# Conditioned block: causal attention, retention heads, routed experts and final norm

A Trainium2 kernel in raw Bass, and a series of changes to it. Each change is traced through the code, then its result is given.

The kernel runs one conditioned layer over 256 tokens, with each engine's program written by hand and ordered by semaphores. The sync engine streams weight chunks into a ring of six slots; the tensor engine consumes them and counts them in `chunk_used`. Within the attention and retention loops it also forms conditioning rows, which the scalar engine copies into one of two halves of `ada_row` and stores to `rows_dram`, counting finished stores per half in `row_stored`. After those loops the rows are read back as gates and modulation, a second norm is taken with `Square` sums, and tokens are routed by one-hot matmuls. An expert loop then computes the gated hidden layer, turns it with the tensor engine, and adds the weighted answers into `xs`.

## The inputs

The reference program's inputs, by name, type and shape:

~~~text
x: float32 [1, 256, 2048]
c: float32 [1, 2048]
w_ada: float32 [1, 2048, 12288]
b_ada: float32 [1, 12288]
norm_mix_w: float32 [1, 2048]
w_in: float32 [1, 2048, 7168]
ret_norm_w: float32 [1, 1024]
w_out: float32 [1, 2048, 2048]
norm_ffn_w: float32 [1, 2048]
w_group: float32 [1, 2048, 4]
b_group: float32 [1, 4]
w_router: float32 [1, 4, 2048, 8]
b_router: float32 [1, 4, 8]
w1: float32 [1, 32, 2048, 512]
w3: float32 [1, 32, 2048, 512]
w2: float32 [1, 32, 512, 2048]
norm_final_w: float32 [2048]
~~~

## The kernel

This version passes the check below. Parts that the changes do not touch are left out, as marked.

~~~python
from contextlib import ExitStack
import concourse.bass as bass
from concourse import mybir
F32 = mybir.dt.float32
I32 = mybir.dt.int32
ALU = mybir.AluOpType
ACT = mybir.ActivationFunctionType
AX = mybir.AxisListType.X
P = 128
D = 2048
T = 256
NB = T // P
K16 = D // P
HEADS, DH = 8, 128
PAIRS = HEADS // 2
RHEADS, DR = 4, 256
CW = 256
SECT = D // CW
E, DE = 32, 512
GROUPS, EPG = 4, 8
K4 = DE // P
CAP = 64
OVER = (2 * T - 1) // CAP
SLOTS = 2 * T + CAP
RING = 6
CH = 4096
EPS = 1e-6
ROUTE_AT, ROUTE = 2816, 1280
TRI = 384
# ... lines 30 to 33 left out
def build(nc, x, c, w_ada, b_ada, norm_mix_w, w_in, ret_norm_w, w_out, norm_ffn_w, w_group, b_group,
          w_router, b_router, w1, w3, w2, norm_final_w, attn_bias, decay, rows_dram, out):
    ctx = ExitStack()
    with ctx:
        def sb(name, shape, dt=F32):
            return ctx.enter_context(nc.sbuf_tensor(name, shape, dt))
        def sem(name):
            return ctx.enter_context(nc.semaphore(name))
# ... lines 42 to 80 left out
        def small(n, rows=P):
            used[0] += n
            assert used[0] <= ROUTE
            return buf_a[0:rows, ROUTE_AT + used[0] - n:ROUTE_AT + used[0]]
# ... lines 85 to 111 left out
        def part(n):
            at[0] += n
            return buf_g[:, at[0] - n:at[0]]
# ... lines 115 to 139 left out
        banks = [ctx.enter_context(nc.psum_tensor(f"bank{i}", [P, 512], F32)) for i in range(8)]
# ... lines 141 to 232 left out
        def slot_cols(n):
            return ring[:, n % RING, :].rearrange("p (k n) -> p k n", k=K16)
        def slot_512(n):
            return ring[:, n % RING, :].rearrange("p (k n) -> p k n", n=512)
        def slot_w2(n):
            return ring[:, n % RING, :].rearrange("p (k n) -> p k n", n=D)
        def wait(eng, s, value):
            if isinstance(value, int) and value <= 0:
                return
            eng.wait_ge(s, value)
        def await_chunk(eng, n, turns=0):
            eng.wait_ge(arrived[n % RING], (turns + n // RING + 1) * 16)
        block = ctx.enter_context(nc.Block())
        @block.sync
        def _(sp):
            def load(n, turns, dst, src):
                wait(sp, chunk_used, turns * RING + (n - RING + 1))
                sp.dma_start(dst, src).then_inc(arrived[n % RING], 16)
            def ada(n, turns, a):
                load(n, turns, slot_cols(n), ada_v[:, :, bass.ds(a * CW, CW)])
            def win(n, turns, col):
                load(n, turns, slot_cols(n), win_v[:, :, bass.ds(col, CW)])
            def expert(n0, turns, e):
                for hf in range(2):
                    for m in range(2):
                        n = n0 + 2 * hf + m
                        load(n, turns, slot_512(n), w13_v[m][:, e, 8 * hf:8 * hf + 8, :].rearrange("p o k n -> p (o k) n"))
                for hf in range(2):
                    n = n0 + 4 + hf
                    load(n, turns, slot_w2(n), w2_v[:, e, 2 * hf:2 * hf + 2, :].rearrange("p o k n -> p (o k) n"))
# ... lines 263 to 285 left out
            with sp.Fori(0, RHEADS // 2) as i:
                for r in range(2):
# ... lines 288 to 291 left out
                    ada(n + 8, i * 3, 2 * SECT + 3 * PAIRS + 5 * r + 4 + i * 10)
            for cc in range(4):
                for hf in range(2):
                    n = C_0 + 2 * cc + hf
                    load(n, 0, slot_512(n), wout_v[:, 8 * hf:8 * hf + 8, cc * 512:(cc + 1) * 512])
            with sp.Fori(0, E) as e:
                expert(D_0, e, bass.ds(e, 1))
# ... lines 299 to 312 left out
        def _(pool):
            nc.gpsimd.memset(c_pad[:], 0.0).then_inc(consts_made, 1)
            nc.gpsimd.memset(ones[:], 1.0).then_inc(consts_made, 1)
            pool.wait_ge(consts_made, 2)
            nc.gpsimd.affine_select(out=ident[:], in_=ones[:], compare_op=ALU.is_equal, fill=0.0, base=0,
                                    pattern=[[-1, P]], channel_multiplier=1).then_inc(consts_made, 1)
            nc.gpsimd.affine_select(out=before[:], in_=ones[:], compare_op=ALU.is_gt, fill=0.0, base=0,
                                    pattern=[[1, P]], channel_multiplier=-1).then_inc(consts_made, 1)
            nc.gpsimd.iota(rev8[:], pattern=[[-1, 8]], base=8, channel_multiplier=0,
                           allow_small_or_imprecise_dtypes=True).then_inc(consts_made, 1)
            nc.gpsimd.iota(e256[:, 0, :], pattern=[[256, E]], base=0, channel_multiplier=0,
                           allow_small_or_imprecise_dtypes=True).then_inc(consts_made, 1)
            nc.gpsimd.iota(key_tab[:, 0:E], pattern=[[256, E]], base=0, channel_multiplier=0,
                           allow_small_or_imprecise_dtypes=True).then_inc(consts_made, 1)
            for hf in range(2):
                pool.wait_ge(consts_made, 7 + hf)
                nc.gpsimd.iota(lane[CAP * hf:CAP * (hf + 1), :], pattern=[[0, 1]], base=0, channel_multiplier=1,
                               allow_small_or_imprecise_dtypes=True).then_inc(consts_made, 1)
            pool.wait_ge(consts_made, 9)
            pool.wait_ge(x1_piece, 4 * NB)
            nc.gpsimd.iota(iota_s, pattern=[[1, 512]], base=0, channel_multiplier=0,
                           allow_small_or_imprecise_dtypes=True).then_inc(iota_ready, 1)
            pool.wait_ge(sq_done, NB + 4 * NB)
            nc.gpsimd.memset(xgT[:, :, 2 * T:SLOTS], 0.0).then_inc(iota_ready, 1)
        @block.tensor
        def _(pe):
            mm = nc.tensor.matmul
            def turn_group(g):
                bank = turn_ps[g % 4]
                for j in range(4):
                    last = nc.tensor.transpose(bank[:, j * P:(j + 1) * P], xn_k[:, j % 2, 2 * g + j // 2, :],
                                               ident[:])
                last.then_inc(turned, 1)
            def ada(n, turns, par, copied):
                await_chunk(pe, n, turns)
                wait(pe, ada_copied, copied)
                w = slot_cols(n)
                for k in range(K16):
                    g = 32 * (k % 4)
                    last = mm(ada_ps[par][g:g + 32, 0:CW], c_pad[:, k, :], w[:, k, :],
                              start=k < 4, stop=k >= K16 - 4)
                last.then_inc(chunk_used, 1)
            def proj_T(n, turns, bank):
                await_chunk(pe, n, turns)
                w = slot_cols(n)
                for h in range(2):
                    for k in range(K16):
                        last = mm(bank[:, h * T:(h + 1) * T], w[:, k, h * P:(h + 1) * P], xnT[:, k, :],
                                  start=k == 0, stop=k == K16 - 1)
                last.then_inc(chunk_used, 1)
            def proj(n, turns, bank):
                await_chunk(pe, n, turns)
                w = slot_cols(n)
                for b in range(NB):
                    for k in range(K16):
                        last = mm(bank[:, b * CW:(b + 1) * CW], xnT[:, k, b * P:(b + 1) * P], w[:, k, :],
                                  start=k == 0, stop=k == K16 - 1)
                last.then_inc(chunk_used, 1)
# ... lines 371 to 382 left out
            for s, rows in enumerate((buf_m, buf_r)):
                rows_k = rows[:, :].rearrange("p (q k) -> p k q", k=K16)
                for k in range(K16):
                    last = mm(sc_ps[:, s * K16 + k:s * K16 + k + 1], rows_k[:, k, :], ones[:, 0:1],
                              start=True, stop=True)
            last.then_inc(cols_made, 1)
            pe.wait_ge(mod_dve, 1)
            pe.wait_ge(mod_act, 1)
            with pe.Fori(0, PAIRS) as i:
# ... lines 392 to 398 left out
                for h, bank in enumerate((sc_ps, sc2_ps)):
                    mm(bank[:, 0:P], qT[:, h, 0:P], kT[:, h, 0:P], start=True, stop=True)
                    mm(bank[:, P:TRI], qT[:, h, P:T], kT[:, h, :], start=True, stop=True).then_inc(scored, 1)
                proj(B1_0 + 4, i, proj_ps[0])
                ada(B1_0 + 5, i, 0, i * 3 + a0 + 1)
                pe.wait_ge(probs_ready, i + 1)
                for h, bank in enumerate((tr_ps, sc2_ps)):
                    for j in range(3):
                        last = nc.tensor.transpose(bank[:, j * P:(j + 1) * P], pp[:, h, j * P:(j + 1) * P], ident[:])
                    last.then_inc(probs_turned, 1)
                pe.wait_ge(p0_out, i * 2 + 2)
                for h, bank in enumerate((pv_ps, tr_ps)):
                    pe.wait_ge((pT0_ready, pT1_ready)[h], i + 1)
                    v = vv[:, :, h * DH:(h + 1) * DH]
                    mm(bank[:, 0:P], v[:, 0, :], ppT[:, h, 0:P], start=True, stop=True)
                    mm(bank[:, P:T], v[:, 0, :], ppT[:, h, P:T], start=True, stop=False)
                    mm(bank[:, P:T], v[:, 1, :], ppT[:, h, T:TRI], start=False, stop=True).then_inc(pv_done, 1)
                pe.wait_ge(mix_dve, i + 1)
                pe.wait_ge(mix_act, i + 1)
            with pe.Fori(0, RHEADS // 2) as i:
                for r in range(2):
# ... lines 420 to 435 left out
                    pe.wait_ge(p0_out, head * 2 + (2 * PAIRS + 2))
                    mm(pv_ps[:, 0:T], scoreT[:, 0:P], vv[:, 0, :], start=True, stop=True)
                    mm(pv_ps[:, T:512], scoreT[:, P:T], vv[:, 0, :], start=True, stop=False)
                    mm(pv_ps[:, T:512], scoreT[:, T:TRI], vv[:, 1, :], start=False, stop=True).then_inc(ret_pv, 1)
                    proj(n + 6, t3, proj_ps[1])
                    ada(n + 7, t3, 1, i * 10 + (a0 + 2))
                    ada(n + 8, t3, 0, i * 10 + (a0 + 3))
                    pe.wait_ge(ret_y, head + 1)
                    for j in range(4):
                        last = nc.tensor.transpose(tr_ps[:, j * P:(j + 1) * P], yy[:, j % 2, (j // 2) * P:(j // 2 + 1) * P],
                                                   ident[:])
                    last.then_inc(ret_turned, 1)
            pe.wait_ge(ret_mix, RHEADS)
            pe.wait_ge(ada_copied, 6 * SECT)
            for cc in range(4):
                wait(pe, x1_piece, NB * (cc - 1))
                for hf in range(2):
                    n = C_0 + 2 * cc + hf
                    await_chunk(pe, n)
                    w = slot_512(n)
                    for b in range(NB):
                        for k in range(8):
                            last = mm(out_ps[cc % 2][b][:, :], mixT[:, 8 * hf + k, b * P:(b + 1) * P], w[:, k, :],
                                      start=hf == 0 and k == 0, stop=hf == 1 and k == 7)
                    last.then_inc(chunk_used, 1)
                if cc == 0:
                    pe.wait_ge(gate_rows, 32)
                    for q in range(4):
                        mm(turn_ps[q][:, :], ones[0:5, :], buf_r[0:5, q * 512:(q + 1) * 512],
                           start=True, stop=True).then_inc(gm_ps, 1)
            pe.wait_ge(xn_ready, 2)
            pe.wait_ge(gm_ready, 4)
            for g in range(8):
                wait(pe, evac_dve if g % 2 == 0 else evac_act, 4 + (g - 4) // 2 + 1 if g >= 4 else 0)
                turn_group(g)
            pe.wait_ge(gatef_rows, 32)
            for q in range(2):
                for half in range(2):
                    last = mm(ada_ps[q][CAP * half:CAP * (half + 1), :], ones[0:5, 0:CAP],
                              buf_r[0:5, half * 1024 + q * 512:half * 1024 + (q + 1) * 512], start=True, stop=True)
                last.then_inc(gf_ps, 1)
            pe.wait_ge(evac_dve, 8)
            pe.wait_ge(evac_act, 8)
            for b in range(NB):
                for k in range(K16):
                    last = mm(proj_ps[0][:, b * 36:(b + 1) * 36], xnT[:, k, b * P:(b + 1) * P], w_route[:, k, :],
                              start=k == 0, stop=k == K16 - 1)
            last.then_inc(logits_ps, 1)
            pe.wait_ge(picks, 1)
            pe.wait_ge(gf_ready, 2)
            cps = proj_ps[1]
            mm(cps[:, 0:E], ones[:], both[:, 0, :], start=True, stop=False)
            mm(cps[:, 0:E], ones[:], both[:, 1, :], start=False, stop=True)
            mm(cps[:, E:2 * E], before[:], both[:, 0, :], start=True, stop=True)
            mm(cps[:, 2 * E:3 * E], ones[:], both[:, 0, :], start=True, stop=False)
            mm(cps[:, 2 * E:3 * E], before[:], both[:, 1, :], start=False, stop=True)
            mm(ada_ps[0][0:E, 0:1], both[:, 0, :], ones[:, 0:1], start=True, stop=False)
            mm(ada_ps[0][0:E, 0:1], both[:, 1, :], ones[:, 0:1], start=False, stop=True).then_inc(counts_ps, 1)
            pe.wait_ge(counts_sb, 1)
            mm(ada_ps[1][:, 0:E], cnt_rep[:, 0, :], before[0:E, 0:E], start=True, stop=True)
            mm(ada_ps[1][:, E:2 * E], cnt_rep[:, 1, :], before[0:E, 0:E], start=True, stop=True).then_inc(starts_ps, 1)
            pe.wait_ge(onehot_ready, 1)
            for k in range(K16):
                if k >= 4:
                    wait(pe, evac_dve if k % 2 == 0 else evac_act, 8 + (k - 4) // 2 + 1)
                for b in range(NB):
                    last = mm(turn_ps[k % 4][:, :], xn_k[:, b, k, :], onehot[:, b, :], start=b == 0, stop=b == 1)
                last.then_inc(gathered, 1)
            pe.wait_ge(diag_ready, 1)
            for b in range(NB):
                last = mm(proj_ps[b][:, :], ones[:], diag[:, b], start=True, stop=True)
            last.then_inc(keys_ps, 1)
            def hidden(n):
                pe.wait_ge(xe_ready, n + 1)
                for hf in range(2):
                    for m in range(2):
                        await_chunk(pe, D_0 + 2 * hf + m, n)
                    w = [slot_512(D_0 + 2 * hf + m) for m in range(2)]
                    for k in range(8):
                        for m in range(2):
                            last = mm(h_ps[CAP * m:CAP * (m + 1), :], xe[:, 8 * hf + k, :], w[m][:, k, :],
                                      start=hf == 0 and k == 0, stop=hf == 1 and k == 7)
                            if k == 7:
                                last.then_inc(chunk_used, 1)
            def turn_hidden(n):
                pe.wait_ge(g_ready, n + 1)
                g_k = gg[0:CAP, :].rearrange("p (q k) -> p k q", k=K4)
                for k in range(K4):
                    last = mm(gt_ps[:, k * CAP:(k + 1) * CAP], g_k[:, k, :], ident[0:CAP, 0:CAP],
                              start=True, stop=True)
                last.then_inc(gT_ps, 1)
            def outputs(n, yg_free):
                pe.wait_ge(gT_ready, n + 1)
                wait(pe, yg_ready, yg_free)
                for hf in range(2):
                    await_chunk(pe, D_0 + 4 + hf, n)
                    w = slot_w2(D_0 + 4 + hf)
                    for k in range(2):
                        for q in range(2):
                            for half in range(2):
                                col = half * 1024 + q * 512
                                last = mm(y_ps[q][CAP * half:CAP * (half + 1), :], ggT[:, 2 * hf + k, :],
                                          w[:, k, col:col + 512], start=hf == 0 and k == 0, stop=hf == 1 and k == 1)
                    last.then_inc(chunk_used, 1)
            def add_up(n):
                pe.wait_ge(comb_ready, n + 1)
                for j in range(4):
                    b, q = j // 2, j % 2
                    if j >= 2:
                        pe.wait_ge(added, n * 4 + (j - 1))
                    for half in range(2):
                        rows = slice(CAP * half, CAP * (half + 1))
                        last = mm(add_ps[2 * (j % 2) + half][:, :], comb[rows, b * P:(b + 1) * P],
                                  yg[rows, q * 512:(q + 1) * 512], start=True, stop=True)
                    last.then_inc(add_done, 1)
            pe.wait_ge(keys_ready, 1)
            pe.wait_ge(evac_dve, 16)
            pe.wait_ge(evac_act, 16)
            hidden(0)
            turn_hidden(0)
            outputs(0, 0)
            with pe.Fori(1, E) as n:
                hidden(n)
                add_up(n - 1)
                turn_hidden(n)
                outputs(n, n)
            add_up(E - 1)
            pe.wait_ge(tables_ready, 1)
            items = pe.value_load(n_over[0:1, 0:1], min_val=0, max_val=OVER)
            with pe.Fori(0, OVER) as t:
                with pe.If(t < items):
                    n = t + E
                    hidden(n)
                    turn_hidden(n)
                    outputs(n, n)
                    add_up(n)
                pe.end_ifs()
        @block.scalar
        def _(act):
            act.wait_ge(small_in, 16)
            act.wait_ge(consts_made, 1)
            nc.scalar.activation(c_pad[:, :, 0], c_col[:], ACT.Silu).then_inc(c_ready, 1)
            act.wait_ge(x_in, 16)
            for b in range(NB):
                nc.scalar.activation(xn[:, b, :], xs[:, b, :], ACT.Square,
                                     accum_out=sumsq[:, b, 0:1]).then_inc(sq_done, 1)
            act.wait_ge(ms_done, 1)
            nc.scalar.activation(rt[:], ms[:], ACT.Sqrt).then_inc(rt_done, 1)
            for g in range(1, 8, 2):
                act.wait_ge(turned, g + 1)
                nc.scalar.copy(xnT[:, 2 * g:2 * g + 2, :].rearrange("p k t -> p (k t)"),
                               turn_ps[g % 4][:, :]).then_inc(evac_act, 1)
            for n in range(N_A):
                act.wait_ge(chunk_used, n + 1)
                rows = buf_m if n < SECT else buf_r
                nc.scalar.copy(rows[:, (n % SECT) * CW:(n % SECT + 1) * CW],
                               ada_ps[n % 2][:, 0:CW]).then_inc(ada_copied, 1)
            act.wait_ge(col_ready, 1)
            for k in range(1, K16, 2):
                last = nc.scalar.activation(xnT[:, k, :], xnT[:, k, :], ACT.Identity, bias=shift[:, k:k + 1],
                                            scale=scale[:, k:k + 1])
            last.then_inc(mod_act, 1)
            def ada_row_out(used, par, stored_before, copied, a):
                act.wait_ge(chunk_used, used)
                if stored_before is not None:
                    act.wait_ge(row_stored[par], stored_before)
                nc.scalar.copy(ada_row[:, par, :], ada_ps[par][:, 0:CW]).then_inc(ada_copied, 1)
                act.wait_ge(ada_copied, copied)
                act.dma_start(rows_dram[:, bass.ds(a * CW, CW)], ada_row[0:P:32, par, :]).then_inc(row_stored[par], 16)
            def attention_rows(i, m, par, before_):
                ada_row_out(i * 6 + (B1_0 + 2 * m + 2), par, before_, i * 3 + (2 * SECT + m + 1),
                            i * 3 + (2 * SECT + m))
            with act.Fori(0, PAIRS) as i:
                attention_rows(i, 0, 0, None)
                act.wait_ge(chunk_used, i * 6 + (B1_0 + 3))
                nc.scalar.copy(kT.rearrange("p h t -> p (h t)"), proj_ps[1][:, :]).then_inc(p1_out, 1)
                attention_rows(i, 1, 1, None)
                act.wait_ge(max_ready, i + 1)
                for h in range(2):
                    for b, (lo, hi) in enumerate(((0, P), (P, TRI))):
                        nc.scalar.activation(pp[:, h, lo:hi], pp[:, h, lo:hi], ACT.Exp, bias=smax[:, b, h:h + 1],
                                             accum_out=ssum[:, b, h:h + 1]).then_inc(exp_done, 1)
                attention_rows(i, 2, 0, i * 32 + 16)
                act.wait_ge(probs_turned, i * 2 + 2)
                nc.scalar.copy(ppT[:, 1, :], sc2_ps[:, 0:TRI]).then_inc(pT1_ready, 1)
                act.wait_ge(pv_done, i * 2 + 2)
                nc.scalar.copy(mixT[:, bass.ds(i * 2 + 1, 1), :], tr_ps[:, 0:T].rearrange("p (o t) -> p o t", o=1)
                               ).then_inc(mix_act, 1)
                act.wait_ge(row_stored[0], i * 32 + 32)
                act.wait_ge(row_stored[1], i * 16 + 16)
            def retention_rows(i, r, m, par, before_):
                a = 2 * SECT + 3 * PAIRS + 5 * r + m
                ada_row_out(i * 18 + (B2_0 + 9 * r + (2 * m + 2 if m < 4 else 9)), par, before_, i * 10 + (a + 1), i * 10 + a)
            with act.Fori(0, RHEADS // 2) as i:
                for r in range(2):
                    s0, s1 = 16 * (2 * PAIRS + 3 * r), 16 * (PAIRS + 2 * r)
                    head = i * 2 + r
                    retention_rows(i, r, 0, 0, None)
                    act.wait_ge(chunk_used, i * 18 + (B2_0 + 9 * r + 3))
                    nc.scalar.copy(kT.rearrange("p h t -> p (h t)"), proj_ps[1][:, :]).then_inc(p1_out, 1)
                    retention_rows(i, r, 1, 1, None)
                    retention_rows(i, r, 2, 0, i * 96 + (s0 + 16))
                    act.wait_ge(ret_pv, head + 1)
                    for b in range(NB):
                        nc.scalar.activation(junk[:, b * DR:(b + 1) * DR], pv_ps[:, b * DR:(b + 1) * DR], ACT.Square,
                                             accum_out=sumsq[:, b, 0:1]).then_inc(ret_sq, 1)
                    act.wait_ge(ret_ms, head + 1)
                    nc.scalar.activation(rt[:], ms[:], ACT.Sqrt).then_inc(ret_rt, 1)
                    act.wait_ge(chunk_used, i * 18 + (B2_0 + 9 * r + 7))
                    nc.scalar.activation(sg.rearrange("p b n -> p (b n)"), proj_ps[1][:, :], ACT.Silu).then_inc(p1_out, 1)
                    retention_rows(i, r, 3, 1, i * 64 + (s1 + 16))
                    retention_rows(i, r, 4, 0, i * 96 + (s0 + 32))
                    act.wait_ge(row_stored[0], i * 96 + (s0 + 48))
                    act.wait_ge(row_stored[1], i * 64 + (s1 + 32))
            act.wait_ge(row_stored[0], 16 * (2 * PAIRS + 3 * RHEADS))
            act.wait_ge(row_stored[1], 16 * (PAIRS + 2 * RHEADS))
            act.wait_ge(cols_made, 1)
            act.dma_start(buf_r[0:4, :], rows_dram[:, 2 * D:3 * D]).then_inc(gate_rows, 16)
            act.dma_start(buf_r[4:5, :], b_ada[:, 2 * D:3 * D]).then_inc(gate_rows, 16)
            for s in range(2):
                act.dma_start(mod_raw[:, :, s, :], rows_dram[:, (3 + s) * D:(4 + s) * D].rearrange(
                    "r (p k) -> p r k", k=K16)).then_inc(mod2_in, 16)
            for q in range(4):
                act.wait_ge(gm_ps, q + 1)
                nc.scalar.copy(buf_m[:, q * 512:(q + 1) * 512], turn_ps[q][:, :]).then_inc(gm_ready, 1)
            act.dma_start(buf_r[0:4, :], rows_dram[:, 5 * D:6 * D]).then_inc(gatef_rows, 16)
            act.dma_start(buf_r[4:5, :], b_ada[:, 5 * D:6 * D]).then_inc(gatef_rows, 16)
            for cc in range(4):
                for b in range(NB):
                    act.wait_ge(x1_piece, NB * cc + b + 1)
                    act.wait_ge(sq_done, NB + NB * cc + b)
                    nc.scalar.activation(junk, xs[:, b, cc * 512:(cc + 1) * 512], ACT.Square,
                                         accum_out=sumsq[:, b, cc:cc + 1]).then_inc(sq_done, 1)
            act.wait_ge(ms_done, 2)
            nc.scalar.activation(rt[:], ms[:], ACT.Sqrt).then_inc(rt_done, 1)
            act.wait_ge(col_ready, 2)
            for g in range(1, 8, 2):
                act.wait_ge(turned, 8 + g + 1)
                for j in range(2):
                    k = 2 * g + j
                    last = nc.scalar.activation(xnT[:, k, :], turn_ps[g % 4][:, j * T:(j + 1) * T], ACT.Identity,
                                                bias=shift[:, k:k + 1], scale=scale[:, k:k + 1])
                last.then_inc(evac_act, 1)
            for q in range(2):
                act.wait_ge(gf_ps, q + 1)
                nc.scalar.copy(gate_f[:, q * 512:(q + 1) * 512], ada_ps[q][:, :]).then_inc(gf_ready, 1)
            for j in range(2):
                act.wait_ge(route_exp_in, j + 1)
                nc.scalar.activation(exp_out[j], exp_in[j], ACT.Exp).then_inc(route_exp, 1)
            act.wait_ge(iota_ready, 2)
            for k in range(1, K16, 2):
                act.wait_ge(gathered, k + 1)
                nc.scalar.activation(xgT[:, k, 0:2 * T], turn_ps[k % 4][:, :], ACT.Identity, bias=shift[:, k:k + 1],
                                     scale=scale[:, k:k + 1]).then_inc(evac_act, 1)
            act.wait_ge(keys_ps, 1)
            act.dma_start(buf_r[:], norm_final_w.partition_broadcast(P)).then_inc(final_w_in, 16)
            def expert_act(n):
                act.wait_ge(chunk_used, n * 6 + (D_0 + 4))
                nc.scalar.activation(sil[0:CAP, :], h_ps[0:CAP, :], ACT.Silu).then_inc(sil_ready, 1)
                act.wait_ge(gT_ps, n + 1)
                nc.scalar.copy(ggT.rearrange("p k s -> p (k s)"), gt_ps[:, 0:K4 * CAP]).then_inc(gT_ready, 1)
            with act.Fori(0, E) as n:
                expert_act(n)
            act.wait_ge(tables_ready, 1)
            items = act.value_load(n_over[0:1, 0:1], min_val=0, max_val=OVER)
            with act.Fori(0, OVER) as t:
                with act.If(t < items):
                    expert_act(t + E)
                act.end_ifs()
            act.wait_ge(ms_done, 3)
            nc.scalar.activation(rt[:], ms[:], ACT.Sqrt).then_inc(rt_done, 1)
        @block.vector
        def _(dve):
            v = nc.vector
            steps = [0]
            def step(ins):
                steps[0] += 1
                ins.then_inc(dve_step, 1)
                dve.wait_ge(dve_step, steps[0])
            def inverse_rms(nth, parts):
                if parts > 1:
                    step(v.tensor_reduce(ms[:], sumsq[:, :, 0:parts], AX, ALU.add))
                    src = ms[:]
                else:
                    src = sumsq[:, :, 0]
                v.tensor_scalar(ms[:], src, 1.0 / D, EPS, ALU.mult, ALU.add).then_inc(ms_done, 1)
                dve.wait_ge(rt_done, nth)
                step(v.reciprocal(rinv[:], rt[:]))
            dve.wait_ge(sq_done, NB)
            inverse_rms(1, 1)
            for b in range(NB):
                last = v.tensor_scalar(xn[:, b, :], xs[:, b, :], rinv[:, b:b + 1], None, ALU.mult)
            last.then_inc(xn_ready, 1)
            for g in range(0, 8, 2):
# ... lines 730 to 744 left out
            with dve.Fori(0, PAIRS) as i:
# ... lines 746 to 755 left out
                dve.wait_ge(logits, i * 4 + 4)
                v.tensor_scalar(smax[:], smax[:], -1.0, None, ALU.mult).then_inc(max_ready, 1)
                dve.wait_ge(exp_done, i * 4 + 4)
                v.reciprocal(sinv[:], ssum[:]).then_inc(ret_step, 1)
                dve.wait_ge(ret_step, i + 1)
                for h in range(2):
                    for b, (lo, hi) in enumerate(((0, P), (P, TRI))):
                        last = v.tensor_scalar(pp[:, h, lo:hi], pp[:, h, lo:hi], sinv[:, b, h:h + 1], None, ALU.mult)
                last.then_inc(probs_ready, 1)
                dve.wait_ge(chunk_used, i * 6 + (B1_0 + 5))
# ... lines 766 to 771 left out
            with dve.Fori(0, RHEADS // 2) as i:
                for r in range(2):
# ... lines 774 to 787 left out
                    for b in range(NB):
                        v.tensor_scalar(yy[:, b, :], pv_ps[:, b * DR:(b + 1) * DR], rinv[:, b:b + 1], None,
                                        ALU.mult).then_inc(ret_step, 1)
                    dve.wait_ge(ret_step, head * 3 + (PAIRS + 3))
# ... lines 792 to 794 left out
                    for j in range(2):
                        last = v.tensor_scalar(mixT[:, bass.ds(head * 2 + (HEADS + j), 1), :],
                                               tr_ps[:, j * T:(j + 1) * T].rearrange("p (o t) -> p o t", o=1),
                                               ret_w[:, bass.ds(head * 2 + j, 1)], None, ALU.mult)
                    last.then_inc(ret_mix, 1)
            tmp = yy.rearrange("p b n -> p (b n)")
            tmps = [tmp, sg.rearrange("p b n -> p (b n)")]
            for cc in range(4):
                dve.wait_ge(chunk_used, C_0 + 2 * cc + 2)
                dve.wait_ge(gm_ready, cc + 1)
                for b in range(NB):
                    step(v.tensor_tensor(tmps[b], out_ps[cc % 2][b][:, :], buf_m[:, cc * 512:(cc + 1) * 512], ALU.mult))
                    piece = xs[:, b, cc * 512:(cc + 1) * 512]
                    v.tensor_tensor(piece, piece, tmps[b], ALU.add).then_inc(x1_piece, 1)
            dve.wait_ge(mod2_in, 32)
# ... lines 810 to 814 left out
            dve.wait_ge(col_ready, 2)
            dve.wait_ge(sq_done, NB + 4 * NB)
            inverse_rms(2, 4)
            for b in range(NB):
                last = v.tensor_scalar(xn[:, b, :], xs[:, b, :], rinv[:, b:b + 1], None, ALU.mult)
            last.then_inc(xn_ready, 1)
            for g in range(0, 8, 2):
# ... lines 822 to 827 left out
            def wide(a, n):
                return a.rearrange("p (b o) -> p b o", o=1).to_broadcast([P, NB, n])
            def const(a, n):
                return a.rearrange("p (o n) -> p o n", o=1).to_broadcast([P, NB, n])
            def pick(values, rev, best, eq, top, onehot_):
                n = values.shape[2]
                step(v.tensor_reduce(best, values, AX, ALU.max))
                step(v.tensor_tensor(eq, values, wide(best, n), ALU.is_equal))
                step(v.tensor_tensor(eq, eq, const(rev, n), ALU.mult))
                step(v.tensor_reduce(top, eq, AX, ALU.max))
                step(v.tensor_tensor(onehot_, const(rev, n), wide(top, n), ALU.is_equal))
# ... lines 839 to 865 left out
            dve.wait_ge(route_exp, 2)
            step(v.tensor_scalar(w_tok[:, 1, :], exp_out[1], 1.0, None, ALU.add))
            step(v.tensor_tensor(w_tok[:, 1, :], w_tok[:, 1, :], gsum, ALU.mult))
            step(v.reciprocal(w_tok[:, 0, :], w_tok[:, 1, :]))
# ... lines 870 to 872 left out
            step(v.tensor_copy(cnt_col[:, 0:1], ada_ps[0][0:E, 0:1]))
            step(v.tensor_scalar(cnt_col[:, 1:2], cnt_col[:, 0:1], float(CAP), None, ALU.is_gt))
            for j in range(2, 4):
                step(v.scalar_tensor_tensor(out=cnt_col[:, 1:2], in0=cnt_col[:, 0:1], scalar=float(CAP * j),
                                            in1=cnt_col[:, 1:2], op0=ALU.is_gt, op1=ALU.add))
            v.tensor_copy(cnt_rep, cnt_col.rearrange("p (q o) -> p q o", o=1).to_broadcast([E, 2, P])).then_inc(counts_sb, 1)
# ... lines 879 to 889 left out
            for b in range(NB):
                step(v.tensor_scalar(onehot[:, b, :], iota_s, slot_key[:, 0, 0, b:b + 1], None, ALU.is_equal))
                last = v.scalar_tensor_tensor(out=onehot[:, b, :], in0=iota_s, scalar=slot_key[:, 0, 1, b:b + 1],
                                              in1=onehot[:, b, :], op0=ALU.is_equal, op1=ALU.add)
            last.then_inc(onehot_ready, 1)
            for b in range(NB):
                for q in range(4):
                    s = slot_key[:, 1, q, b:b + 1] if q < 2 else w_tok[:, q - 2, b:b + 1]
                    last = v.tensor_scalar(diag[:, b, q, :], ident[:], s, None, ALU.mult)
            last.then_inc(diag_ready, 1)
            dve.wait_ge(iota_ready, 2)
# ... lines 901 to 931 left out
            def fetch(n):
                dve.wait_ge(chunk_used, n * 6 + (D_0 - 2))
                s = dve.value_load(start_tab[0:1, bass.ds(n, 1)], min_val=0, max_val=2 * T)
                v.tensor_copy(xe, xgT[:, :, bass.ds(s, CAP)]).then_inc(xe_ready, 1)
            def gate_answers(n):
                dve.wait_ge(chunk_used, n * 6 + (D_0 + 6))
                for q in range(2):
                    last = v.tensor_tensor(yg[:, q * 512:(q + 1) * 512], y_ps[q][:, :], gate_f[:, q * 512:(q + 1) * 512],
                                           ALU.mult)
                last.then_inc(yg_ready, 1)
            def weights_of(n):
                v.tensor_tensor(key_col[:], lane[:], key_tab[:, bass.ds(n, 1)], ALU.add).then_inc(comb_step, 1)
                dve.wait_ge(comb_step, n * 3 + 1)
                v.scalar_tensor_tensor(out=comb, in0=keys[:, 0, :], scalar=key_col[:, 0:1], in1=keys[:, 2, :],
                                       op0=ALU.is_equal, op1=ALU.mult).then_inc(comb_step, 1)
                v.scalar_tensor_tensor(out=comb2, in0=keys[:, 1, :], scalar=key_col[:, 0:1], in1=keys[:, 3, :],
                                       op0=ALU.is_equal, op1=ALU.mult).then_inc(comb_step, 1)
                dve.wait_ge(comb_step, n * 3 + 3)
                dve.wait_ge(yg_ready, n + 1)
                v.tensor_tensor(comb, comb, comb2, ALU.add).then_inc(comb_ready, 1)
            def gated(n):
                dve.wait_ge(sil_ready, n + 1)
                v.tensor_tensor(gg[0:CAP, :], sil[0:CAP, :], h_ps[CAP:2 * CAP, :], ALU.mult).then_inc(g_ready, 1)
            def add_answers(n):
                for j in range(4):
                    b, q = j // 2, j % 2
                    dve.wait_ge(add_done, n * 4 + (j + 1))
                    for half in range(2):
                        col = half * 1024 + q * 512
                        piece = xs[:, b, col:col + 512]
                        last = v.tensor_tensor(piece, piece, add_ps[2 * (j % 2) + half][:, :], ALU.add)
                    last.then_inc(added, 1)
# ... lines 964 to 1015 left out
_INS = ["x", "c", "w_ada", "b_ada", "norm_mix_w", "w_in", "ret_norm_w", "w_out", "norm_ffn_w", "w_group",
        "b_group", "w_router", "b_router", "w1", "w3", "w2", "norm_final_w"]
def kernel(**inputs):
    import numpy as np
    import concourse.bacc as bacc
    from concourse.bass_utils import run_bass_kernel_spmd as run
    nc = bacc.Bacc("TRN2", target_bir_lowering=False, num_devices=1)
    arrays = {f"in_{n}": np.ascontiguousarray(inputs[n]) for n in _INS}
    arrays["attn_bias"], arrays["decay"] = masks()
    args = [nc.dram_tensor(n, a.shape, mybir.dt.from_np(a.dtype), kind="ExternalInput").ap() for n, a in arrays.items()]
    rows_dram = nc.dram_tensor("ada_rows", [4, 6 * D], F32, kind="Internal").ap()
    out = nc.dram_tensor("out", [1, T, D], F32, kind="ExternalOutput").ap()
    build(nc, *args, rows_dram, out)
    return run(nc, [arrays], core_ids=[0]).results[0]["out"]
~~~

## The check

Each version is built for the chip and then run in the instruction-level simulator with its race detector on. The run must end, and the outputs must be finite and agree with the reference within bounds. A version can fail by a data race (a PSUM bank conflict among them), a semaphore race, a deadlock, NaN or inf, wrong values, a read of memory that it has not written, or a refusal by the build. The simulator fills memory that was never written with NaN and refuses most reads of bytes that still belong to an earlier tile.

## Change 1, to the kernel above

~~~diff
--- before.py
+++ after.py
@@ -621,8 +621,6 @@
                 act.wait_ge(pv_done, i * 2 + 2)
                 nc.scalar.copy(mixT[:, bass.ds(i * 2 + 1, 1), :], tr_ps[:, 0:T].rearrange("p (o t) -> p o t", o=1)
                                ).then_inc(mix_act, 1)
-                act.wait_ge(row_stored[0], i * 32 + 32)
-                act.wait_ge(row_stored[1], i * 16 + 16)
             def retention_rows(i, r, m, par, before_):
                 a = 2 * SECT + 3 * PAIRS + 5 * r + m
                 ada_row_out(i * 18 + (B2_0 + 9 * r + (2 * m + 2 if m < 4 else 9)), par, before_, i * 10 + (a + 1), i * 10 + a)
~~~

The change removes the two `row_stored` waits that close each turn of the scalar engine's attention loop. Two things are to be checked: whether every store that reads a half of `ada_row` has finished before a later `ada_row_out` copies into that half, and whether each remaining `row_stored` wait reaches its value only when the stores it stands for have all landed.

`attention_rows` stores twice per turn from half 0 of `ada_row` (m = 0 and m = 2) and once from half 1 (m = 1). Each store adds 16 to `row_stored[par]`. Inside a turn only m = 2 carries a wait, `i * 32 + 16`; m = 0 and m = 1 pass `None`.

On turn 0 the scalar engine waits for 16, copies the m = 2 row into half 0 and starts the store that will bring `row_stored[0]` to 32. Turn 1 opens with `attention_rows(i, 0, 0, None)`. Its copy waits on `chunk_used`, which counts consumed weight chunks and no stores, and then overwrites half 0 with only 16 seen. That store can still be reading the half.

The remaining waits do count fully: m = 2 of turn 1 asks for 48 with three stores issued, so all must have landed. Half 1 has the same gap at turn 1's m = 1 copy, but that copy stands later in the program. The half 0 copy is met first, as a data race.

Verdict: it fails with a data race.

Result: the version failed with a data race.

~~~text
RaceCondition: Single-core race (core 0)
WRITE(ada_row) without proper synchronization with prior op READ(ada_row) that updates row_stored0 to 32, but this WRITE only waited on row_stored0 >= 16. The prior op is SDMA packets on HWDGE queue of Activation (qActDynamicHW) engines 0,1,2,3 (#2 on engine 0).
Prior Instruction I-2283 : ACT DMACopy out=[dt.float32@ada_rows_set:R[Activation_tmp_2281][[12288, 4], [1, 256]], R64[Activation_bcreg1_lo:Activation_bcreg1_hi]] in=[dt.float32@ada_row_set:[[16384, 4], [1, 256]], R64[Activation_bcreg1_lo:Activation_bcreg1_hi]] queue=qActDynamicHW mode=Copy oob_is_err=True cce_op=AluOpType.bypass single_packet=False ant_dge_precooked=False  update:S[row_stored0]+=16
[cut]
~~~

## Change 2, to the kernel above

~~~diff
--- before.py
+++ after.py
@@ -597,8 +597,7 @@
             last.then_inc(mod_act, 1)
             def ada_row_out(used, par, stored_before, copied, a):
                 act.wait_ge(chunk_used, used)
-                if stored_before is not None:
-                    act.wait_ge(row_stored[par], stored_before)
+                wait(act, row_stored[par], stored_before)
                 nc.scalar.copy(ada_row[:, par, :], ada_ps[par][:, 0:CW]).then_inc(ada_copied, 1)
                 act.wait_ge(ada_copied, copied)
                 act.dma_start(rows_dram[:, bass.ds(a * CW, CW)], ada_row[0:P:32, par, :]).then_inc(row_stored[par], 16)
@@ -606,10 +605,10 @@
                 ada_row_out(i * 6 + (B1_0 + 2 * m + 2), par, before_, i * 3 + (2 * SECT + m + 1),
                             i * 3 + (2 * SECT + m))
             with act.Fori(0, PAIRS) as i:
-                attention_rows(i, 0, 0, None)
+                attention_rows(i, 0, 0, i * 32)
                 act.wait_ge(chunk_used, i * 6 + (B1_0 + 3))
                 nc.scalar.copy(kT.rearrange("p h t -> p (h t)"), proj_ps[1][:, :]).then_inc(p1_out, 1)
-                attention_rows(i, 1, 1, None)
+                attention_rows(i, 1, 1, i * 16)
                 act.wait_ge(max_ready, i + 1)
                 for h in range(2):
                     for b, (lo, hi) in enumerate(((0, P), (P, TRI))):
@@ -621,8 +620,6 @@
                 act.wait_ge(pv_done, i * 2 + 2)
                 nc.scalar.copy(mixT[:, bass.ds(i * 2 + 1, 1), :], tr_ps[:, 0:T].rearrange("p (o t) -> p o t", o=1)
                                ).then_inc(mix_act, 1)
-                act.wait_ge(row_stored[0], i * 32 + 32)
-                act.wait_ge(row_stored[1], i * 16 + 16)
             def retention_rows(i, r, m, par, before_):
                 a = 2 * SECT + 3 * PAIRS + 5 * r + m
                 ada_row_out(i * 18 + (B2_0 + 9 * r + (2 * m + 2 if m < 4 else 9)), par, before_, i * 10 + (a + 1), i * 10 + a)
@@ -630,10 +627,10 @@
                 for r in range(2):
                     s0, s1 = 16 * (2 * PAIRS + 3 * r), 16 * (PAIRS + 2 * r)
                     head = i * 2 + r
-                    retention_rows(i, r, 0, 0, None)
+                    retention_rows(i, r, 0, 0, i * 96 + s0)
                     act.wait_ge(chunk_used, i * 18 + (B2_0 + 9 * r + 3))
                     nc.scalar.copy(kT.rearrange("p h t -> p (h t)"), proj_ps[1][:, :]).then_inc(p1_out, 1)
-                    retention_rows(i, r, 1, 1, None)
+                    retention_rows(i, r, 1, 1, i * 64 + s1)
                     retention_rows(i, r, 2, 0, i * 96 + (s0 + 16))
                     act.wait_ge(ret_pv, head + 1)
                     for b in range(NB):
~~~

The change gives the first copy into each half of `ada_row`, in both loops, a `row_stored` wait through `wait`, and drops the waits that close an attention turn. Two things are to be checked: whether each new value counts every earlier store from that half, across both loops, and whether `wait` handles every value it is passed, including `i * 32` and `i * 16` on the first turn.

Each store adds 16. An attention turn stores twice from half 0 and once from half 1, so before turn i the counts are 32i and 16i, exactly `i * 32` and `i * 16`; m = 2 adds its turn's first store with `i * 32 + 16`. Four turns leave 128 and 64. A retention head stores three times from half 0 and twice from half 1, so before head 2i + r the counts are 16 * (8 + 3 * (2i + r)) = `i * 96 + s0` and 16 * (4 + 2 * (2i + r)) = `i * 64 + s1`. Each value is the total issued on its semaphore, so every earlier read of that half has ended before the copy.

`wait` returns early only for an int at or below zero. `i` comes from `act.Fori`, so `i * 32` is a runtime value and goes to `eng.wait_ge`; on the first turn it asks for 0, which holds at once. All four calls that passed `None` now pass a count, so no `None` reaches `wait_ge`.

Verdict: it passes the check.

Result: the version passed the check.

## Change 3, on top of change 2

~~~diff
--- before.py
+++ after.py
@@ -642,8 +642,6 @@
                     nc.scalar.activation(sg.rearrange("p b n -> p (b n)"), proj_ps[1][:, :], ACT.Silu).then_inc(p1_out, 1)
                     retention_rows(i, r, 3, 1, i * 64 + (s1 + 16))
                     retention_rows(i, r, 4, 0, i * 96 + (s0 + 32))
-                    act.wait_ge(row_stored[0], i * 96 + (s0 + 48))
-                    act.wait_ge(row_stored[1], i * 64 + (s1 + 32))
             act.wait_ge(row_stored[0], 16 * (2 * PAIRS + 3 * RHEADS))
             act.wait_ge(row_stored[1], 16 * (PAIRS + 2 * RHEADS))
             act.wait_ge(cols_made, 1)
~~~

The change removes the two `row_stored` waits that close each head in the scalar engine's retention loop. Two things are to be checked: whether the waits before the next head's copies cover the last store from each half of `ada_row`, and whether the waits after the loop cover every store to `rows_dram` before it is read into `buf_r` and `mod_raw`.

Each retention head stores from half 0 at m = 0, 2 and 4 and from half 1 at m = 1 and 3. In the version it starts from, m = 0 waits for `i * 96 + s0` and m = 1 for `i * 64 + s1`. At i = 0, r = 1, half 0 has had 8 attention stores and 3 from the first head: 11 stores, 176, and s0 = 16 * (8 + 3) = 176. Half 1 has had 4 + 2 = 6 stores, 96, and s1 = 16 * (4 + 2) = 96. At i = 1, r = 0 the counts are 14 and 8 stores, and the waits are 96 + 128 = 224 and 64 + 64 = 128. The last store of the earlier head, m = 4 or m = 3, is inside each value.

After the loop the waits ask for 16 * (8 + 12) = 320 and 16 * (4 + 8) = 192, the full 20 and 12 stores. Those 32 stores carry column index 16 to 47, which is `2 * D` to `6 * D` of `rows_dram`. The loads into `buf_r` and `mod_raw` are issued behind both waits, so they read finished rows.

Verdict: it passes the check.

Result: the version passed the check.

## Change 4, to the kernel above

~~~diff
--- before.py
+++ after.py
@@ -630,10 +630,10 @@
                 for r in range(2):
                     s0, s1 = 16 * (2 * PAIRS + 3 * r), 16 * (PAIRS + 2 * r)
                     head = i * 2 + r
-                    retention_rows(i, r, 0, 0, None)
+                    retention_rows(i, r, 0, 0, i * 96 + s0)
                     act.wait_ge(chunk_used, i * 18 + (B2_0 + 9 * r + 3))
                     nc.scalar.copy(kT.rearrange("p h t -> p (h t)"), proj_ps[1][:, :]).then_inc(p1_out, 1)
-                    retention_rows(i, r, 1, 1, None)
+                    retention_rows(i, r, 1, 1, i * 64 + s1)
                     retention_rows(i, r, 2, 0, i * 96 + (s0 + 16))
                     act.wait_ge(ret_pv, head + 1)
                     for b in range(NB):
@@ -645,8 +645,6 @@
                     nc.scalar.activation(sg.rearrange("p b n -> p (b n)"), proj_ps[1][:, :], ACT.Silu).then_inc(p1_out, 1)
                     retention_rows(i, r, 3, 1, i * 64 + (s1 + 16))
                     retention_rows(i, r, 4, 0, i * 96 + (s0 + 32))
-                    act.wait_ge(row_stored[0], i * 96 + (s0 + 48))
-                    act.wait_ge(row_stored[1], i * 64 + (s1 + 32))
             act.wait_ge(row_stored[0], 16 * (2 * PAIRS + 3 * RHEADS))
             act.wait_ge(row_stored[1], 16 * (PAIRS + 2 * RHEADS))
             act.wait_ge(cols_made, 1)
~~~

The change moves the retention loop's `row_stored` waits from the end of each head to the first copy into each half of `ada_row`. Two things are to be checked: whether `i * 96 + s0` and `i * 64 + s1` equal the full count of earlier stores from each half, and whether all stores to `rows_dram` have landed before the loads that follow the loop.

The attention loop still closes each turn with `i * 32 + 32` and `i * 16 + 16`, so it ends with `row_stored` seen at 128 and 64. The first head's new waits are `s0` = 16 * 8 = 128 and `s1` = 16 * 4 = 64, the same totals. Each head then adds three stores to half 0 and two to half 1. At the last head, i = 1 and r = 1, earlier stores number 8 + 9 = 17 and 4 + 6 = 10, which is 272 and 160; the waits are 96 + 176 = 272 and 64 + 96 = 160. Inside a head `s0 + 16`, `s0 + 32` and `s1 + 16` each add the head's own earlier stores from that half. No copy starts while a store still reads its half.

Behind the loop the scalar engine waits for 16 * (2 * 4 + 3 * 4) = 320 and 16 * (4 + 2 * 4) = 192. Those equal the 20 and 12 stores issued from the two halves. The loads from `rows_dram` into `buf_r` and `mod_raw` follow on the same engine, so every row has landed.

Verdict: it passes the check.

Result: the version passed the check.

## Change 5, to the kernel above

~~~diff
--- before.py
+++ after.py
@@ -645,8 +645,6 @@
                     nc.scalar.activation(sg.rearrange("p b n -> p (b n)"), proj_ps[1][:, :], ACT.Silu).then_inc(p1_out, 1)
                     retention_rows(i, r, 3, 1, i * 64 + (s1 + 16))
                     retention_rows(i, r, 4, 0, i * 96 + (s0 + 32))
-                    act.wait_ge(row_stored[0], i * 96 + (s0 + 48))
-                    act.wait_ge(row_stored[1], i * 64 + (s1 + 32))
             act.wait_ge(row_stored[0], 16 * (2 * PAIRS + 3 * RHEADS))
             act.wait_ge(row_stored[1], 16 * (PAIRS + 2 * RHEADS))
             act.wait_ge(cols_made, 1)
~~~

The change removes the two `row_stored` waits that close each head in the retention loop and leaves the `None` arguments as they are. Two things are to be checked: whether each half of `ada_row` has been read by its last store before the next head's `retention_rows` writes it, and whether each remaining `row_stored` wait identifies the particular stores it needs when several are in flight.

Head 0 enters with `row_stored` at 128 and 64, from 8 and 4 attention stores. On half 0, m = 0 passes `None`, m = 2 waits for 144 and m = 4 for 160. The m = 4 copy is then followed by the eleventh store, which will bring `row_stored[0]` to 176. Head 1 opens with `retention_rows(i, r, 0, 0, None)`: its copy waits for `chunk_used` only and writes half 0 with 160 seen. The Trainium skill's page "DMA: Bandwidth & Descriptors" says that only the full 16 of a transfer means its data has landed, so that store can still be reading the half.

The remaining waits do identify their stores. In head 1, m = 2 asks for 176 + 16 = 192 with twelve issued, and m = 3 asks for 96 + 16 = 112 with seven issued; each is the whole total. They stand behind the unguarded copies, though.

Half 1 has a like gap: head 1's m = 1 copy follows head 0's m = 3 store with 80 of 96 seen. The half 0 copy comes earlier in the program, so the data race is met there.

Verdict: it fails with a data race.

Result: the version failed with a data race.

~~~text
RaceCondition: Single-core race (core 0)
WRITE(ada_row) without proper synchronization with prior op READ(ada_row) that updates row_stored0 to 176, but this WRITE only waited on row_stored0 >= 160. The prior op is SDMA packets on HWDGE queue of Activation (qActDynamicHW) engines 0,1,2,3 (#16 on engine 0).
Prior Instruction I-2410 : ACT DMACopy out=[dt.float32@ada_rows_set:R[Activation_tmp_2408][[12288, 4], [1, 256]], R64[Activation_bcreg1_lo:Activation_bcreg1_hi]] in=[dt.float32@ada_row_set:[[16384, 4], [1, 256]], R64[Activation_bcreg1_lo:Activation_bcreg1_hi]] queue=qActDynamicHW mode=Copy oob_is_err=True cce_op=AluOpType.bypass single_packet=False ant_dge_precooked=False  update:S[row_stored0]+=16
[cut]
~~~

## Change 6, on top of change 3

~~~diff
--- before.py
+++ after.py
@@ -521,8 +521,7 @@
                 pe.wait_ge(g_ready, n + 1)
                 g_k = gg[0:CAP, :].rearrange("p (q k) -> p k q", k=K4)
                 for k in range(K4):
-                    last = mm(gt_ps[:, k * CAP:(k + 1) * CAP], g_k[:, k, :], ident[0:CAP, 0:CAP],
-                              start=True, stop=True)
+                    last = nc.tensor.transpose(gt_ps[:, k * CAP:(k + 1) * CAP], g_k[:, k, :], ident[0:CAP, 0:CAP])
                 last.then_inc(gT_ps, 1)
             def outputs(n, yg_free):
                 pe.wait_ge(gT_ready, n + 1)
~~~

The change replaces the identity matmuls in `turn_hidden` with `nc.tensor.transpose` on the same operands. Two things are to be checked: whether the strided `g_k[:, k, :]`, `ident[0:CAP, 0:CAP]` and the `gt_ps` slice have shapes and dtypes that a transpose accepts, and whether all four blocks of `gt_ps` hold the values `ggT` needs when `gT_ps` is raised.

`gg[0:CAP, :]` is 64 rows of 512, and `g_k[:, k, :]` takes every fourth element: 64 partitions by 128. `ident[0:CAP, 0:CAP]` is 64 by 64, and the `gt_ps` slice is 128 by 64. The Trainium skill's page "TensorE: Matmul & The Clock Gate" gives a transpose as `out = in.T @ identity`, here 128 by 64 times 64 by 64, the product that the matmul formed with `g_k` as its stationary operand. `sb` defaults to F32 and the banks are declared F32, so 4-byte values go into 4-byte words.

The four blocks fill columns 0 to 255 of `gt_ps` without overlap. Each is finished by one instruction and none accumulates, so a later block leaves earlier data alone. The same page says that matmuls complete in program order, so `gT_ps` on the fourth covers all four.

The scalar engine waits for `gT_ps` at n + 1, copies `gt_ps[:, 0:K4 * CAP]` into `ggT` and raises `gT_ready`. `outputs` waits for that before the tensor engine reaches the next `turn_hidden`, so the blocks are read before they are replaced.

Verdict: it passes the check.

Result: the version passed the check.
